# A change to a kernel

A Trainium2 kernel in raw Bass. Each change is traced through the code before it is run; then its result is given, and at the end why.

## The inputs

From the reference program:

~~~python
D_MODEL = 1024
BATCH = 1
SEQ = 256
DEPTH = 4
N_MIXERS = 3
N_A_LAYERS = (DEPTH + 2) // 3
N_B_LAYERS = (DEPTH + 1) // 3
N_C_LAYERS = DEPTH // 3
RMS_EPS = 1e-6
CONV_W = 3
NA_HEAD_DIM = 64
NA_HEADS = D_MODEL // NA_HEAD_DIM
GRID_W = 64
NA_MAX_ROWS = 8
NA_COLS = 16
NA_QCOLS = 16
NA_SPAN = NA_QCOLS + NA_COLS
HYENA_ORDER = 2
HYENA_BANDS = 16
HYENA_EMB = 1 + 2 * HYENA_BANDS
HYENA_FILTER_HIDDEN = 64
HYENA_DECAY_TARGET = 1e-2
HYENA_FAST_DECAY = 0.3
HYENA_SLOW_DECAY = 1.5
FFN_HIDDEN = ((8 * D_MODEL + 3 * 256 - 1) // (3 * 256)) * 256
DEPTH_2 = 1
N_META = 16
CHUNK = 128
META_PAD = (-N_META) % CHUNK
RET_HEADS = 8
RET_DK = 64
RET_DV = 128
RET_QK_W = RET_HEADS * RET_DK
RET_V_W = RET_HEADS * RET_DV
MLA_HEADS = 8
MLA_Q_RANK = 384
MLA_KV_RANK = 256
MLA_NOPE = 64
MLA_ROPE = 32
MLA_DV = 64
MLA_QK = MLA_NOPE + MLA_ROPE
D_FF = ((-(-8 * D_MODEL // 3) + 255) // 256) * 256
ROPE_BASE = 10000.0
GN_EPS = 1e-5
D_IN = int(sum(SPLIT_SIZES))
def setup_inputs(seed=0):
    out = dict(first_inputs(seed))
    for name, value in second_inputs(seed + 1).items():
        if name != "x":
            out[name + "_2"] = value
    return out
def setup_inputs(seed=0):
    import zlib
    import numpy as np
    out = dict(_drawn_inputs(seed))
    spreads = {}
    factors = {'b_q_norm_g': 8.0,
     'b_k_norm_g': 8.0,
     'b_rpb': 8.0,
     'c_short_b': 7.004,
     'c_f_b1': 8.0,
     'c_f_b2': 8.0,
     'c_f_freq': 8.0,
     'norm_mix_w_2': 8.0,
     'ret_gn_w_2': 8.0,
     'mla_q_norm_w_2': 8.0,
     'mla_kv_norm_w_2': 8.0,
     'norm_ffn_w_2': 7.53}
    for name, (base, spread) in spreads.items():
        noise = np.random.default_rng([zlib.crc32(name.encode()), seed]).standard_normal(out[name].shape)
        drawn = base * np.exp(spread * noise) if base else spread * noise
        out[name] = __import__('jax').numpy.asarray(drawn.astype(out[name].dtype))
    for name, factor in factors.items():
        out[name] = (out[name] * factor).astype(out[name].dtype)
    return out
~~~

## The kernel

This version passes the check below. Parts that the changes do not touch are left out, as marked.

~~~python
import math
from contextlib import ExitStack
import numpy as np
import concourse.bass as bass
from concourse import mybir
F32 = mybir.dt.float32
F32R = mybir.dt.float32r
ALU = mybir.AluOpType
ACT = mybir.ActivationFunctionType
AXX = mybir.AxisListType.X
P = 128
D = 1024
C = D // P
SEQ, META = 256, 16
L = SEQ + META
FF = 2816
FC = FF // P
DEPTH = 4
K8, K11 = 8, FC // 2
RING = 4
SLOT = K11 * P
EPS = 1e-6
GN_EPS = 1e-5
KINDS = ("conv", "attention", "hyena", "conv")
NH, HD, GW = 16, 64, 64
RH, RDK, RDV = 8, 64, 128
MH, NOPE, ROPE, MDV = 8, 64, 32, 64
MQK = NOPE + ROPE
QR, KR = 384, 256
JT = [(0, 128), (128, 128), (256, 16)]
QT = [(0, 128), (128, 128)]
EMB, FHID, NFFT = 33, 64, 2 * SEQ
# ... lines 33 to 53 left out
GRID_ROWS = SEQ // GW
# ... lines 55 to 58 left out
        self.name, self.n, self.k, self.p0, self.t0, self.b0 = name, panels, k, panel0, tile0, bank0
# ... lines 60 to 76 left out
PH, ORDER, PANELS = plan()
RTAB = {"center": 0, "rot": P, "cos": 2 * P, "sin": 2 * P + L}
NRTAB = 2 * P + 2 * L
RW = 512
ROFF = (2 * P, P, 0)
MTAB = {"rot": 0, "cos": P, "sin": P + L}
NMTAB = P + 2 * L
HC = 512
HJ = HC // P
YBASE = {"in0": 0, "in1": 8, "in2": 16, "in3": 24, "ret": 32, "mla": 40, "mrg": 44}
# ... lines 87 to 93 left out
class Chain:
    def __init__(self, eng, sem):
        self.eng, self.sem, self.n = eng, sem, 0
    def __call__(self, ins):
        self.n = self.n + 1
        ins.then_inc(self.sem, 1)
        self.eng.wait_ge(self.sem, self.n)
def build(nc, a, out):
    ctx = ExitStack()
    def sem(name):
        return ctx.enter_context(nc.semaphore(name))
    def sb(name, shape, dt=F32):
        return ctx.enter_context(nc.sbuf_tensor(name, shape, dt))
    def overlay(scope, parts):
        got = {}
        with ExitStack() as stage:
            for name, shape, dt in parts:
                got[name] = stage.enter_context(nc.sbuf_tensor(f"{scope}_{name}", shape, dt))
        return got
# ... lines 113 to 117 left out
    mlx = overlay("mlx", [("s", [P, 3, 2, L], F32), ("pt", [P, 2, 3, SEQ], F32)])
# ... lines 119 to 122 left out
    eps = sb("eps", [P, 2])
    sumsq = sb("sumsq", [P, L])
    square = sb("square", [P, 2, L])
    root = sb("root", [P, L])
    rinv = sb("rinv", [P, L])
    mean_sq = sb("mean_sq", [P, L])
    newton = sb("newton", [P, L])
    gate = sb("gate", [P, 2, L])
    silu = sb("silu", [P, 2, L])
    up = sb("up", [P, 2, L])
    hid = sb("hid", [P, 2, L])
    filt_hid = sb("filt_hid", [P, SEQ])
    bank = [ctx.enter_context(nc.psum_tensor(f"bank{i}", [P, 512], F32)) for i in range(8)]
# ... lines 136 to 141 left out
    at = overlay("att", Y + [("qkv", [P, 24, SEQ], F32), ("sq", [P, 4, SEQ], F32), ("km", [NH, SEQ], F32),
# ... lines 143 to 145 left out
                             ("pt", [P, 2, 4, P], F32), ("vt", [P, 8, 4, P], F32), ("mx", [P, 3, 4], F32),
                             ("sm", [P, 3, 4], F32), ("rs", [P, 3, 4], F32)])
    hy = overlay("hy", Y + [("z", [P, 24, SEQ], F32), ("rawz", [P, 2, SEQ + 2], F32),
                            ("H", [P, 2, 5, HC], F32), ("frY", [P, 4, HC], F32), ("t1", [P, HC], F32),
                            ("fdft", [P, 2, 2 * SEQ], F32), ("hdft", [P, 4 * P + 4], F32), ("idft", [P, 4, SEQ], F32),
                            ("decay", [P, 2, HC], F32), ("w3", [P, 2, HC], F32), ("inv", [P, 2, HJ], F32)]) | hyx
    rt_parts = Y + [("t", [P, 24, L], F32), ("yc", [P, RH, SEQ], F32), ("var", [P, RH, SEQ], F32),
                    ("ge", [P, SEQ + RH * RW], F32), ("sd", [P, 2, 3, SEQ], F32)]
    rt = overlay("ret", rt_parts + [("vt", [P, 3, D], F32), ("tab", [P, NRTAB], F32)])
    rx = overlay("rel", rt_parts + [("rel", [P, 2, RW], F32), ("e2", [P, 2, RW], F32), ("lg", [P, 2, RH], F32),
                                    ("dec", [P, 2, RH], F32)])
    RETY = [("retyh", [P, C, L], F32R), ("retyl", [P, C, L], F32R)]
    ML0 = RETY + [("yh", [P, 4, L], F32R), ("yl", [P, 4, L], F32R)]
    gate_rows = rt["ge"][:, 0:16 * SEQ].rearrange("p (j n) -> p j n", j=16)
    latents = rt["t"][:, 8:14, :]
# ... lines 161 to 174 stand in the diff
        return hy["frY"][:, 0:2, :] if n == 0 else hy["am"][:]
    def spectrum_bank(n, i):
        return bank[(0, 1, 2, 0, 2)[i] + (0 if n else 4)]
    def back_bank(u, j):
        return bank[j + (4 if u == 3 else 0)]
    def sum_bank(n):
        return bank[3 if n else 7]
    pair = gate[:].rearrange("p a b -> p (a b)")[:, 0:HC]
    middle = square[:].rearrange("p a b -> p (a b)")[0:1, 0:HC]
    mg = overlay("mrg", ML0 + [("yh2", [P, C, L], F32R), ("yl2", [P, C, L], F32R), ("r", [P, C, SEQ], F32)])
    def v(name, m=0):
        return vec[:, bass.ds(VEC[name] + m, 1)]
    def k_(name, n, rows=P):
        return con[0:rows, CON[name]:CON[name] + n]
    ident, ones = k_("ident", P), k_("ones", P)
    A = slice(META, L)
    B = slice(0, L)
    Q = slice(0, SEQ)
    def roped_cols(i):
        return A if i < 4 else B
    def latent_cols(g):
        return Q if g == 0 else B
    loaded = [sem(f"panel_loaded{i}") for i in range(RING)]
    start_loaded = sem("start_loaded")
    filt_loaded = sem("filt_loaded")
    panel_hi, panel_lo, panel_used = sem("panel_hi"), sem("panel_lo"), sem("panel_used")
    bank_free = sem("proj_bank_free")
    x_hi, x_lo = sem("x_hi"), sem("x_lo")
    norm_total, root_ready, rinv_ready = sem("norm_total"), sem("root_ready"), sem("rinv_ready")
    squared, sum_added = sem("squared"), sem("sum_added")
    gate_silu, hid_ready, hid_hi, hid_lo = sem("gate_silu"), sem("hid_ready"), sem("hid_hi"), sem("hid_lo")
    y_ready, y_hi, y_lo = sem("y_ready"), sem("y_hi"), sem("y_lo")
    dve_chain, act_chain, pool_chain = sem("dve_chain"), sem("act_chain"), sem("pool_chain")
    eps_set = sem("eps_set")
    filt_ps, filt_arg, filt_sin = sem("filt_ps"), sem("filt_arg"), sem("filt_sin")
    bias_loaded, bias_masked = sem("bias_loaded"), sem("bias_masked")
    na = {s: sem(f"na_{s}") for s in ("loaded", "squared", "sums", "k_root", "k_inv", "spread", "k_ready", "q_root",
                                      "q_ready", "vps", "vt", "scores", "biased", "exp", "p", "turned", "pt", "out")}
    hs = {s: sem(f"hy_{s}") for s in ("tables", "filter_in", "ws", "F", "ab", "abs", "am", "norm", "inv", "Hps", "even",
# ... lines 214 to 220 stand in the diff
    first_squares = sem("first_squares")
    conv_in, first_tap = sem("conv_in"), sem("first_tap")
    out_ready, stored = sem("out_ready"), sem("stored")
    SUMS = C + 1
    block = ctx.enter_context(nc.Block())
    ATT_V = [(PH["in1"].b0 + 16) % 4, (PH["in1"].b0 + 17) % 4]
    ATT_O = [(PH["in1"].b0 + 18) % 4, (PH["in1"].b0 + 19) % 4]
    GATE = PH["in_gate"]
    RET_Y = [bank[(GATE.b0 + 2) % 4], bank[(GATE.b0 + 3) % 4]]
    def gate_place(j):
        if j == 15:
            return 5, GATE.t0 + j + 4
        return (GATE.b0 + j % 2) % 4, GATE.t0 + j + (1 if j < 2 else 3)
# ... lines 234 to 242 left out
    def _(sp):
        sp.dma_start(x[:, :, A], a["xT"]).then_inc(start_loaded, 16)
        sp.dma_start(x[:, :, 0:META], a["metaT"]).then_inc(start_loaded, 16)
        sp.dma_start(vec[:], a["vec"]).then_inc(start_loaded, 16)
        sp.dma_start(con[:], a["con"]).then_inc(start_loaded, 16)
        sp.dma_start(filt_in[:], a["filt_in"]).then_inc(filt_loaded, 16)
        sp.dma_start(filt_w2[:], a["filt_w2"]).then_inc(filt_loaded, 16)
        def panels(ph, first, n):
            src, width = (a["w8"], K8 * P) if ph.k == K8 else (a["w11"], K11 * P)
            def one(i, j):
                p = ph.p0 + first + j + 4 * i
                slot = (ph.p0 + first + j) % RING
                if ph.p0 + first >= RING:
                    sp.wait_ge(panel_lo, p - RING + 1)
                sp.dma_start(raw[:, slot, 0:width], src[ph.block0 + first + j + 4 * i]).then_inc(loaded[slot], 16)
            if n >= 8:
                with sp.Fori(0, n // 4) as i:
                    for j in range(4):
                        one(i, j)
                for j in range(n % 4):
                    one(n // 4, j)
            else:
                for j in range(n):
                    one(0, j)
# ... lines 267 to 274 left out
        for name in ORDER:
# ... lines 276 to 279 left out
            elif name == "up0":
                panels(ph, 0, 8)
                sp.dma_start(at["tab"][:], a["att_tab"]).then_inc(na["loaded"], 16)
                for q in range(4):
                    panels(ph, 8 + 4 * q, 4)
                    sp.dma_start(at["bias"][:, 2 * q:2 * q + 2], a["bias"][:, 2 * q:2 * q + 2]).then_inc(bias_loaded, 16)
                panels(ph, 24, ph.n - 24)
            elif name == "in2":
                panels(ph, 0, 8)
                sp.wait_ge(panel_used, ph.p0)
                sp.dma_start(hy["fdft"][:], a["fdft"]).then_inc(hs["tables"], 16)
                sp.dma_start(hy["idft"][:], a["idft"]).then_inc(hs["tables"], 16)
                sp.dma_start(hy["hdft"][:], a["hdft"]).then_inc(hs["tables"], 16)
                filter_inputs(0)
                panels(ph, 8, 16)
            elif name == "out2":
                for n in range(1, 4):
                    if n == 2:
                        panels(ph, 0, 4)
                    sp.wait_ge(hs["ab"], 2 * n)
                    sp.wait_ge(hs["ws"], n)
                    filter_inputs(n)
                panels(ph, 4, 4)
            elif name == f"down{DEPTH - 1}":
                sp.wait_ge(panel_used, PH[f"up{DEPTH - 1}"].p0)
                sp.dma_start(rx["rel"][:], a["ret_rel"]).then_inc(re["loaded"], 16)
                sp.dma_start(rx["dec"][:], a["decays"].broadcast_to([P, 2, RH])).then_inc(re["loaded"], 16)
# ... lines 307 to 317 stand in the diff
                panels(ph, 0, ph.n)
        for m in range(C):
            sp.wait_ge(out_ready, m + 1)
            sp.dma_start(out[:, m, :], x[:, m, A]).then_inc(stored, 16)
        sp.wait_ge(stored, 16 * C)
    @block.tensor
    def _(pe):
        def panel(ph, i, j, hi, lo, cols, ready, place=None):
            slot = (ph.p0 + j) % RING
            pe.wait_ge(panel_lo, ph.p0 + j + 1 + 4 * i)
            if ph.name == "mla_out":
                groups = [(2 * j, range(4)), (2 * j + 1, range(4))]
            elif ph.k == K11:
                groups = [(j // 2, range(K11 * (j % 2), K11 * (j % 2) + K11))]
            else:
                groups = [(j, range(K8))]
            w = 0
            for tile, ks in groups:
                ps = bank[(ph.b0 + tile) % 4 if place is None else place[0]][:, 0:cols.stop - cols.start]
                if place is not None:
                    pe.wait_ge(bank_free, place[1])
                elif ph.k == K11 and j % 2 == 0:
                    pe.wait_ge(bank_free, ph.t0 + tile + 3 + 2 * i)
                elif ph.k == K8:
                    pe.wait_ge(bank_free, ph.t0 + tile + 1 + (8 if ph.name == "mla_out" else 4) * i)
# ... lines 343 to 353 left out
        def first_panels(ph, hi, lo, cols, ready, norm, norm_cols):
            for j in range(2):
                pe.wait_ge(panel_lo, ph.p0 + j + 1)
                pe.wait_ge(bank_free, ph.t0 + j + 1)
# ... lines 358 to 379 left out
        def product(name, hi, lo, cols, ready, norm=None):
# ... lines 381 to 405 left out
        def attention(norm):
            ph = PH["in1"]
            def tab(name, at0, n, rows=P):
                return at["tab"][0:rows, ATAB[name] + at0:ATAB[name] + at0 + n]
            def head_sums(m):
                pe.wait_ge(na["squared"], m + 1)
                if m < 8:
                    pe.matmul(bank[4][0:NH, 0:SEQ], tab("kind", NH * m, NH), at["sq"][:, m % 4, :], start=m == 0,
                              stop=m == 7).then_inc(na["sums"], 1)
# ... lines 415 to 436 left out
            def scores(u):
# ... lines 438 to 442 left out
                rows = slice(HD * (u % 2), HD * (u % 2) + HD)
# ... lines 444 to 459 left out
            def weigh_values(u):
# ... lines 461 to 465 left out
                rows = slice(HD * (u % 2), HD * (u % 2) + HD)
# ... lines 467 to 496 left out
        def hyena(norm):
            def filters(n):
# ... lines 499 to 503 left out
                for r in range(2):
                    if n >= 2:
                        pe.wait_ge(hs["Y"], 2 * (n - 2) + r + 1)
                    for part in range(2):
                        rows = slice(FHID * part, FHID * part + FHID)
# ... lines 509 to 520 left out
            def filter_spectra(n):
                for i, (part, r) in enumerate(((0, 0), (0, 1), (1, 0), (1, 1), (0, 0))):
                    if i >= 3:
                        pe.wait_ge(hs["even"], 2 * n + i - 2)
                    rows = slice(0, P if i < 4 else 1)
# ... lines 526 to 570 left out
            pe.wait_ge(bank_free, tiles_out(PH["in2"]))
# ... lines 572 to 615 left out
        def retention():
            panel(PH["in_mla"], 0, 0, xh, xl, A, None)
            pe.wait_ge(bank_free, tiles_out(PH["in_ret"]))
            pe.wait_ge(re["tab"], 16)
            rot = rt["tab"][:, RTAB["rot"]:RTAB["rot"] + P]
            centre = rt["tab"][:, RTAB["center"]:RTAB["center"] + P]
            for i in range(8):
                if i >= 2:
                    pe.wait_ge(re["roped"], i - 1)
                cols = roped_cols(i)
                pe.matmul(bank[4 + i % 2][:, 0:cols.stop - cols.start], rot, rt["t"][:, i, cols], start=True,
                          stop=True).then_inc(re["rot"], 1)
                if i >= 2:
                    pe.wait_ge(re["vt"], i - 1)
# ... lines 630 to 632 left out
                mm.then_inc(re["vps"], 1)
# ... lines 634 to 637 left out
            def scores(g):
                if g:
                    pe.wait_ge(re["sd"], 2 * g)
                    pe.wait_ge(re["var"], 2 * g)
                for d, r in ((0, 0), (1, 0), (0, 1), (1, 1), (0, 2), (1, 2)):
                    t0, tn = JT[r]
                    rows = slice(RDK * d, RDK * d + RDK)
                    ps = bank[6 + d][0:tn, Q] if r == 2 else bank[4 + d][:, SEQ * r:SEQ * r + SEQ]
                    mm = pe.matmul(ps, rt["t"][rows, 4 + g, t0:t0 + tn], rt["t"][rows, g, A], start=True, stop=True)
                mm.then_inc(re["scores"], 1)
            def outputs(h):
                pe.wait_ge(re["sd"], h + 1)
                if h >= 2:
                    pe.wait_ge(re["yc"], h - 1)
                for r, (t0, tn) in enumerate(JT):
                    mm = pe.matmul(RET_Y[h % 2][:, Q], rt["vt"][0:tn, r, h * P:(h + 1) * P],
                                   rt["sd"][0:tn, h % 2, r, :], start=r == 0, stop=r == 2)
                mm.then_inc(re["yps"], 1)
            def square_sums(g):
                if g:
                    pe.wait_ge(re["var"], 2 * g)
                for d in range(2):
# ... lines 660 to 701 stand in the diff
                h = t
                if h < MH:
                    if h:
                        pe.wait_ge(ms["k"], h)
                    for i in range(3):
                        mm = pe.matmul(bank[0][0:MQK, Q], ml["uq"][:, i, h * MQK:(h + 1) * MQK], latents[:, i, A],
                                       start=i == 0, stop=i == 2)
                    mm.then_inc(ms["qps"], 1)
                if t == 0:
                    gate_panel(15)
                if 2 <= t < 10:
                    if t == 2:
                        pe.wait_ge(y_lo, YBASE["ret"] + C)
                    ro = PH["ret_out"]
                    panel(ro, 0, t - 2, rt["yh"], rt["yl"], A, None, (5, ro.t0 + t + 2))
                if h < MH:
                    pe.wait_ge(ms["qraw"], h + 1)
                    if h:
                        pe.wait_ge(ms["q"], h)
                    pe.matmul(bank[1][0:MQK, Q], rot, ml["qraw"][0:MQK, :], start=True,
                              stop=True).then_inc(ms["rot"], 1)
                    for i in range(2):
                        mm = pe.matmul(bank[0][0:NOPE, B], ml["uk"][:, i, h * NOPE:(h + 1) * NOPE],
                                       latents[:, 3 + i, :], start=i == 0, stop=i == 1)
                    mm.then_inc(ms["kps"], 1)
                h = t - 4
                if 0 <= h < MH:
                    pe.wait_ge(ms["pt"], h + 1)
                    if h >= 2 and h % 2 == 0:
# ... lines 731 to 737 stand in the diff
                if 0 <= h < MH:
                    pe.wait_ge(ms["q"], h + 1)
                    pe.wait_ge(ms["k"], h + 1)
                    if h:
                        pe.wait_ge(ms["exp"], h)
                    for r, (t0, tn) in enumerate(QT):
                        mm = pe.matmul(bank[3 + r][0:tn, B], ml["q"][0:MQK, h % 2, t0:t0 + tn],
                                       ml["k"][0:MQK, h % 2, :], start=True, stop=True)
                    mm.then_inc(ms["scores"], 1)
                h = t - 3
                if 0 <= h < MH:
# ... lines 749 to 757 left out
            pe.wait_ge(y_lo, YBASE["mla"] + 4)
# ... lines 759 to 789 left out
    def steps(eng, ph, first, n, step, chain=None, per=0, ahead=4, loop=True):
# ... lines 791 to 813 left out
    def _(act):
        link = Chain(act, act_chain)
        def split_hi(ph, first, i, j, k):
            if k is None:
                return
            p = ph.p0 + first + j
            act.wait_ge(loaded[p % RING], 16 * (p // RING + 2) + 16 * i)
            act.wait_ge(panel_used, p + 1 + 4 * i)
            nc.scalar.copy(whi[:, p % RING, 0:k * P], raw[:, p % RING, 0:k * P]).then_inc(panel_hi, 1)
        def norm_root(norm, cols):
            act.wait_ge(norm_total, norm + 1)
            nc.scalar.activation(root[:, cols], bank[7][:, cols], ACT.Sqrt, bias=eps[:, 0:1],
                                 scale=1.0 / D).then_inc(root_ready, 1)
        def only_split(ph, first=0, n=None):
# ... lines 828 to 830 left out
        def residual_split(ph, gain, norm, cols):
            half = ph.k == K11
            def step(i, j, k):
                m = j // 2 + 2 * i if half else j + 4 * i
                if not half or j % 2:
                    act.wait_ge(bank_free, ph.t0 + m + 5)
                    if gain is not None:
                        nc.scalar.activation(xh[:, m, cols], x[:, m, cols], ACT.Identity,
                                             scale=v(gain[0], gain[1] + m)).then_inc(x_hi, 1)
# ... lines 840 to 846 left out
        def first_taps(ph, first, n):
            def step(i, j, k):
                m = j + 4 * i
                split_hi(ph, first, i, j, k)
                if ph.name == "in2":
                    act.wait_ge(bank_free, ph.t0 + j + 5 + 4 * i)
                    src, dst, bias = hy["rawz"][:, j % 2, 0:SEQ], hy["z"][:, m, :], v("c_bias", m)
                else:
                    act.wait_ge(conv_in, TAPS[ph.name] - (24 if ph.name == "in3" else 0) + j + 1 + 4 * i)
                    src, dst, bias = cm["cu"][:, j % 2, 0:SEQ], cm["cv"][:, m, :], 0.0
                nc.scalar.activation(dst, src, ACT.Identity, bias=bias,
                                     scale=conv_tap(ph.name, m)).then_inc(first_tap, 1)
# ... lines 859 to 880 left out
        def attention():
            ph = PH["in1"]
            def square(m):
# ... lines 884 to 886 left out
                nc.scalar.activation(at["sq"][:, m % 4, :], at["qkv"][:, m, :], ACT.Square,
                                     scale=HD ** -0.5).then_inc(na["squared"], 1)
            for m in range(16):
                split_hi(ph, 0, 0, m, K8)
                square(m)
                if m == 9:
                    act.wait_ge(na["sums"], 8)
                    nc.scalar.activation(at["kt"][:], bank[4][0:NH, 0:SEQ], ACT.Sqrt,
                                         bias=eps[0:NH, 0:1]).then_inc(na["k_root"], 1)
            for t in range(11):
                if t == 1:
                    act.wait_ge(na["sums"], 16)
                    nc.scalar.activation(at["qt"][:], bank[5][:, 0:2 * NH], ACT.Sqrt,
                                         bias=eps[:, 0:1]).then_inc(na["q_root"], 1)
# ... lines 901 to 903 left out
                if 0 <= c < 8:
                    act.wait_ge(na["vps"], c + 1)
                    nc.scalar.copy(at["vt"][:, c].rearrange("p a b -> p (a b)"), bank[7][:]).then_inc(na["vt"], 1)
                u = t - 1
                if 0 <= u < 8:
                    act.wait_ge(na["biased"], u + 1)
                    for i in range(4):
                        e = nc.scalar.activation(at["s"][:, u % 3, i, :], at["s"][:, u % 3, i, :], ACT.Exp,
                                                 bias=at["mx"][:, u % 3, i:i + 1], scale=-1.0,
# ... lines 913 to 915 left out
                if 0 <= u < 8:
# ... lines 917 to 919 left out
                    nc.scalar.copy(at["pt"][:, u % 2].rearrange("p a b -> p (a b)"), bank[6][:]).then_inc(na["pt"], 1)
        def hyena():
# ... lines 922 to 927 left out
            def even_parts(n):
# ... lines 929 to 934 left out
                nc.scalar.copy(middle, spectrum_bank(n, 4)[0:1, :]).then_inc(hs["middle"], 1)
            def edges(n):
# ... lines 937 to 941 left out
                nc.scalar.copy(H[0:1, 1, :], middle).then_inc(hs["H"], 1)
            def turned(u):
                act.wait_ge(hs["turned"], u + 1)
                nc.scalar.copy(hy["ut"][:, 0, :], bank[2][:])
                nc.scalar.copy(hy["ut"][:, 1, :], bank[3][:]).then_inc(hs["ut"], 1)
# ... lines 947 to 964 left out
        def decay(h):
# ... lines 966 to 968 left out
            nc.scalar.activation(rx["e2"][:, h % 2, :], rx["rel"][:, 1, :], ACT.Exp,
                                 scale=rx["lg"][:, 1, h:h + 1]).then_inc(re["e"], 1)
        def retention_in():
            ph = PH["in_ret"]
            only_split(ph, 0, 4)
            act.wait_ge(re["loaded"], 32)
            nc.scalar.activation(rx["lg"][:], rx["dec"][:], ACT.Exp).then_inc(re["lg"], 1)
# ... lines 976 to 978 left out
                decay(2 * g)
                decay(2 * g + 1)
                only_split(ph, 8 + 4 * g, 4)
        def retention():
            act.wait_ge(bank_free, tiles_out(PH["in_ret"]))
            act.wait_ge(re["E"], RH)
            for i in range(8):
                act.wait_ge(re["vps"], i + 1)
                nc.scalar.copy(rt["vt"][:, 0:2, i * P:(i + 1) * P],
                               bank[6 + i % 2][:, 0:2 * P].rearrange("p (a b) -> p a b", a=2))
                nc.scalar.copy(rt["vt"][0:JT[2][1], 2, i * P:(i + 1) * P],
# ... lines 990 to 995 stand in the diff
                split_hi(GATE, 0, 0, 3 * g, K8)
                split_hi(GATE, 0, 0, 3 * g + 1, K8)
                for h in (2 * g, 2 * g + 1):
                    act.wait_ge(re["yps"], h + 1)
                    if h >= 2:
                        act.wait_ge(re["vps2"], h - 1)
                    nc.scalar.activation(gate[:, h % 2, Q], RET_Y[h % 2][:, Q], ACT.Square).then_inc(re["squared"], 1)
                    nc.scalar.copy(rt["yc"][:, h, :], RET_Y[h % 2][:, Q]).then_inc(re["yc"], 1)
                split_hi(GATE, 0, 0, 3 * g + 2, K8)
                act.wait_ge(re["vps2"], 2 * g + 2)
                for h in (2 * g, 2 * g + 1):
                    nc.scalar.activation(rt["var"][:, h, :], bank[7][:, SEQ * (h % 2):SEQ * (h % 2) + SEQ], ACT.Identity,
                                         bias=eps[:, 1:2], scale=1.0 / RDV).then_inc(re["var"], 1)
                if g == 1:
                    var = rt["var"][:, 0:RH // 2, :]
                    act.wait_ge(re["var"], RH // 2)
                    link(nc.scalar.activation(var, var, ACT.Ln))
                    nc.scalar.activation(var, var, ACT.Exp, scale=-0.5).then_inc(re["rr"], 1)
        def latent():
# ... lines 1015 to 1047 stand in the diff
                    act.wait_ge(ms["qps"], h + 1)
                    if h:
                        act.wait_ge(ms["q"], h)
                    nc.scalar.copy(ml["qraw"][0:MQK, :], bank[0][0:MQK, Q]).then_inc(ms["qraw"], 1)
                    act.wait_ge(ms["kps"], h + 1)
                    if h >= 2:
                        act.wait_ge(ms["scores"], h - 1)
                    nc.scalar.copy(ml["k"][NOPE:MQK, h % 2, :], keys_roped[NOPE:MQK, 0, :])
                    nc.scalar.copy(ml["k"][0:NOPE, h % 2, :], bank[0][0:NOPE, B]).then_inc(ms["k"], 1)
                h = t - 3
                if 0 <= h < MH:
                    act.wait_ge(ms["turned"], h + 1)
# ... lines 1060 to 1063 left out
                    nc.scalar.copy(ml["pt"][:, h % 2, 1, :], bank[7][:, Q]).then_inc(ms["pt"], 1)
                h = t - 1
                if 0 <= h < MH:
# ... lines 1067 to 1069 left out
                    for r, (t0, tn) in enumerate(QT):
                        e = nc.scalar.activation(ml["s"][0:tn, h % 3, r, :], bank[3 + r][0:tn, B], ACT.Exp,
                                                 bias=ml["mx"][0:tn, h % 3, r:r + 1], scale=MQK ** -0.5,
# ... lines 1073 to 1079 left out
            act.wait_ge(bank_free, GATE.t0 + 16 + 4)
# ... lines 1081 to 1083 left out
        nc.scalar.activation(cm["cv"][:], x[:, :, A], ACT.Square).then_inc(first_squares, 1)
# ... lines 1085 to 1087 left out
        for p in range(RING):
            act.wait_ge(loaded[p], 16)
            nc.scalar.copy(whi[:, p, 0:K8 * P], raw[:, p, 0:K8 * P]).then_inc(panel_hi, 1)
# ... lines 1091 to 1120 left out
        for j in range(4):
            for u in range(2):
                m = 2 * j + u
                act.wait_ge(y_ready, YR["mrg"] + m + 1)
                nc.scalar.copy(mg["yh2"][:, m, A], hid[:, u, Q]).then_inc(y_hi, 1)
# ... lines 1126 to 1133 left out
    def _(pool):
        link = Chain(pool, pool_chain)
        pool.wait_ge(start_loaded, 64)
        def mask_bias():
            pool.wait_ge(bias_loaded, 64)
            pool.wait_ge(na["loaded"], 16)
            bias = at["bias"][:].rearrange("p u (i r) k -> p (u i) (r k)", i=2)
            mask = at["tab"][:, ATAB["mask"]:ATAB["mask"] + 2 * P]
            for h in range(NH):
                pool.wait_ge(panel_lo, PH["up0"].p0 + 26 + h)
                nc.gpsimd.tensor_tensor(bias[:, h], bias[:, h], mask, ALU.add).then_inc(bias_masked, 1)
# ... lines 1145 to 1148 left out
    def _(dve):
        link = Chain(dve, dve_chain)
        V = nc.vector
# ... lines 1152 to 1193 left out
        def scaled(ph, first, n, dst, keep=None):
# ... lines 1195 to 1267 left out
        def y_from_bank(bufs, c, ps, cols, y0, order=lambda ap: ap):
# ... lines 1269 to 1287 left out
                V.tensor_tensor(at["kr"][:], at["kr"][:], at["kt"][:], ALU.mult).then_inc(na["k_inv"], 1)
# ... lines 1289 to 1291 left out
                V.scalar_tensor_tensor(out=k, in0=k, scalar=at["gain"][:],
                                       in1=bank[6 + m // 2 % 2][:, SEQ * (m % 2):SEQ * (m % 2) + SEQ], op0=ALU.mult,
                                       op1=ALU.mult).then_inc(na["k_ready"], 1)
# ... lines 1295 to 1325 left out
            link(V.tensor_tensor(at["gain"][:], v("q_g"), v("k_g"), ALU.mult))
# ... lines 1327 to 1350 left out
        def hyena():
# ... lines 1352 to 1411 left out
            for n in range(4):
# ... lines 1413 to 1416 left out
                for f in range(2):
# ... lines 1418 to 1425 left out
                    V.tensor_tensor(Yv[:, 2 + f, :], Yv[:, 2 + f, :], hy["t1"][:], ALU.add).then_inc(hs["Y"], 1)
# ... lines 1427 to 1452 left out
        def retention():
# ... lines 1454 to 1466 left out
            dve.wait_ge(re["tab"], 16)
            cos, sin = (rt["tab"][:, RTAB[s]:RTAB[s] + L] for s in ("cos", "sin"))
            ph_mla = PH["in_mla"]
            latent_tile = scaled(ph_mla, 0, 6, lambda j, m: latents[:, m, A if m < QR // P else B])
            for i in range(8):
                dve.wait_ge(re["rot"], i + 1)
                cols = roped_cols(i)
                n = cols.stop - cols.start
                t = rt["t"][:, i, cols]
                V.tensor_tensor(t, t, cos[:, cols], ALU.mult)
                link(V.tensor_tensor(up[:, 0, 0:n], bank[4 + i % 2][:, 0:n], sin[:, cols], ALU.mult))
                V.tensor_tensor(t, t, up[:, 0, 0:n], ALU.add).then_inc(re["roped"], 1)
                dve.wait_ge(re["roped"], i + 1)
                if i < 6:
                    dve.wait_ge(re["vps"], i + 1)
# ... lines 1482 to 1487 stand in the diff
                        dve.wait_ge(re["yps"], h - 1)
                    for r, (t0, tn) in enumerate(JT):
                        d = h % 2
                        ps = bank[6 + d][0:tn, Q] if r == 2 else bank[4 + d][:, SEQ * r:SEQ * r + SEQ]
                        e = V.scalar_tensor_tensor(out=rt["sd"][0:tn, d, r, :], in0=ps, scalar=RDK ** -0.5,
                                                   in1=decay_of(h)[0:tn, ROFF[r]:ROFF[r] + SEQ],
                                                   op0=ALU.mult, op1=ALU.mult)
                    e.then_inc(re["sd"], 1)
# ... lines 1496 to 1502 stand in the diff
            dve.wait_ge(panel_used, GATE.p0 + j + 1)
            V.tensor_tensor(gate_rows[:, j, :], bank[gate_place(j)[0]][:, Q], rinv[:, A], ALU.mult).then_inc(bank_free, 1)
            split_lo(GATE, 0, 0, j, K8)
        def retention_out(h):
            dve.wait_ge(re["silu"], 8)
            dve.wait_ge(re["rr"], h // (RH // 2) + 1)
            link(V.tensor_tensor(up[:, 1, Q], rt["yc"][:, h, :], rt["var"][:, h, :], ALU.mult))
# ... lines 1510 to 1542 stand in the diff
            for t in range(MH + 5):
                h = t - 5
                if 0 <= h < MH and h % 2:
                    dve.wait_ge(ms["out"], h + 1)
                    y_from_bank(ml, h // 2, bank[2][:, Q], A, YBASE["mla"])
                h = t - 2
                if 0 <= h < MH:
                    dve.wait_ge(ms["exp"], h + 1)
                    link(V.reciprocal(ml["rs"][:, h % 3, :], ml["sm"][:, h % 3, :]))
                    for r, (t0, tn) in enumerate(QT):
                        s = ml["s"][0:tn, h % 3, r, :]
                        e = V.tensor_scalar(s, s, ml["rs"][0:tn, h % 3, r:r + 1], None, ALU.mult)
# ... lines 1555 to 1557 left out
                if 2 <= t < 10:
# ... lines 1559 to 1561 left out
                    V.tensor_tensor(mg["r"][:, j, :], bank[5][:, Q], gate_rows[:, j, :], ALU.mult).then_inc(bank_free, 1)
                    split_lo(ph_ro, 0, 0, j, K8)
                h = t
                if h < MH:
                    q = ml["q"][0:MQK, h % 2, :]
                    dve.wait_ge(ms["qraw"], h + 1)
                    if h >= 2:
                        dve.wait_ge(ms["scores"], h - 1)
                    V.tensor_tensor(q, ml["qraw"][0:MQK, :], cos[:, A], ALU.mult)
                    dve.wait_ge(ms["rot"], h + 1)
                    link(V.tensor_tensor(up[0:MQK, 0, Q], bank[1][0:MQK, Q], sin[:, A], ALU.mult))
                    V.tensor_tensor(q, q, up[0:MQK, 0, Q], ALU.add).then_inc(ms["q"], 1)
                h = t - 1
                if 0 <= h < MH:
                    dve.wait_ge(ms["scores"], h + 1)
# ... lines 1577 to 1582 left out
        V.memset(eps[:, 1:2], GN_EPS).then_inc(eps_set, 1)
        V.memset(gate[:, 0, 0:2], 0.0).then_inc(bank_free, 4)
# ... lines 1585 to 1593 left out
        def filter_argument(layer):
            dve.wait_ge(filt_ps, layer + 1)
            F_, S_ = slice(0, P), slice(0, SEQ)
            arg, turns, r = up[F_, 0, S_], up[F_, 1, S_], filt_x[:]
            bias = v(("f_b1", "f_b2")[layer])[F_, :]
# ... lines 1599 to 1630 left out
        for j in range(4):
            dve.wait_ge(panel_used, ph_mo.p0 + j + 1)
            for u in range(2):
                m = 2 * j + u
                V.tensor_tensor(up[:, u, Q], bank[(ph_mo.b0 + m) % 4][:, Q], gate_rows[:, 8 + m, :],
                                ALU.mult).then_inc(bank_free, 1)
                dve.wait_ge(bank_free, ph_mo.t0 + m + 5)
                V.tensor_tensor(hid[:, u, Q], up[:, u, Q], mg["r"][:, m, :], ALU.add).then_inc(y_ready, 1)
# ... lines 1639 to 1654 left out
def shape_constants():
# ... lines 1656 to 1667 left out
    for r in range(2):
# ... lines 1669 to 1671 left out
        c0 = np.clip(qc - 8, 0, GW - 16)[:, None]
        att[:, ATAB["mask"] + P * r:ATAB["mask"] + P * (r + 1)] = np.where((kc >= c0) & (kc < c0 + 16), 0, -1e30)
    def rope(rows, half, first):
        inv = (f(10000.0) ** (-np.arange(half, dtype=f) / f(half))).astype(f)
        ang = (np.arange(L, dtype=f)[:, None] * inv[None]).astype(f)
        cos, sin, rot = np.ones((P, L), f), np.zeros((P, L), f), np.zeros((P, P), f)
# ... lines 1678 to 1685 left out
    ret = np.zeros((P, NRTAB), f)
    ret[:, 0:P] = np.eye(P) - 1.0 / P
    rot, cos, sin = rope(P, RDK // 2, 0)
# ... lines 1689 to 1693 left out
    mla = np.zeros((P, NMTAB), f)
    rot, cos, sin = rope(MQK, ROPE // 2, NOPE)
# ... lines 1696 to 1723 left out
def lay_out(w):
    cols = lambda t: t.reshape(-1, P).T
# ... lines 1726 to 1732 left out
    def add(ts):
# ... lines 1734 to 1766 left out
    con, att_tab, ret_tab, ret_rel, mla_tab, fdft, hdft, idft, zT, decay = shape_constants()
    q = P * np.arange(2)[:, None] + np.arange(P)[None]
    k = np.array(WINDOW)[q // QB][:, :, None] + np.arange(P)
    rows = k % GRID_ROWS - (q % GRID_ROWS)[:, :, None] + 7
    near = np.clip(k // GRID_ROWS - (q // GRID_ROWS)[:, :, None] + 15, 0, 30)
    heads = [4 * (u // 2) + u % 2 + 2 * n for u in range(8) for n in range(2)]
    bias = w["b_rpb"][0][heads][:, rows, near].reshape(8, 2, 2, P, P).transpose(3, 0, 1, 2, 4).reshape(P, 8, 4, P)
# ... lines 1774 to 1794 left out
~~~

## The check

Each version is built for the chip and then run in the instruction-level simulator with its race detector on. The run must end, and the outputs must be finite and agree with the reference within bounds. A version can fail by a data race, a semaphore race, a deadlock, NaN or inf, wrong values, a read of memory that it has not written, or a refusal by the build. The simulator fills memory that was never written with NaN and refuses most reads of bytes that still belong to an earlier tile.

## Change 1, to the kernel above

~~~diff
--- before.py
+++ after.py
@@ -161,14 +161,20 @@
     keys_roped = rt["t"][:, 14:16, :]
     def decay_of(h):
         return rt["ge"][:, SEQ + RW * h:SEQ + RW * h + RW]
-    lat = overlay("lat", RETY + [("sq", [P, 3, L], F32), ("rr", [P, 2, L], F32), ("ms", [P, L], F32), ("nw", [P, L], F32)])
-    ml = overlay("mla", ML0 + [("c", [P, 6, L], F32), ("kr", [P, 2, L], F32), ("vt", [P, 3, MH * MDV], F32),
-                               ("q", [P, 2, SEQ], F32), ("pad", [P, 8 * L - 3 * MH * MDV - 2 * SEQ], F32),
+    def flat(t):
+        return t[:].rearrange("p a b -> p (a b)")[:, 0:MH * MDV]
+    mla_vt = [flat(silu), flat(square), flat(gate)]
+    latent_sq = [silu[:, 0, :], silu[:, 1, :], square[:, 0, :], square[:, 1, :], gate[:, 0, :]]
+    latent_rr = [sumsq, root]
+    uv = [rt["t"][:, 4 * i:4 * i + 2, :].rearrange("p a b -> p (a b)")[:, 0:MH * MDV] for i in range(2)]
+    ml = overlay("mla", ML0 + [("c", [P, 6, L], F32), ("kr", [P, 2, L], F32),
+                               ("q", [P, 2, SEQ], F32), ("pad", [P, 8 * L - 2 * SEQ], F32),
                                ("res", [P, C, SEQ], F32), ("qraw", [P, SEQ], F32), ("k", [P, 2, L], F32),
                                ("mx", [P, 3, 2], F32), ("sm", [P, 3, 2], F32), ("rs", [P, 3, 2], F32),
                                ("pad2", [P, RH * SEQ - SEQ - 2 * L - 18], F32), ("g", [P, 16, SEQ], F32),
                                ("uq", [P, 3, MH * MQK], F32), ("uk", [P, 2, MH * NOPE], F32),
-                               ("uv", [P, 2, MH * MDV], F32), ("tab", [P, NMTAB], F32)]) | mlx
+                               ("pad3", [P, SEQ + RH * RW + 6 * SEQ + 3 * D - 16 * SEQ - 3 * MH * MQK - 2 * MH * NOPE],
+                                F32), ("tab", [P, NMTAB], F32)]) | mlx
     def filter_parts(n):
         return [hy["H"][:, 1, 2 * p:2 * p + 2, :] if n == 0 else hy["ab"][:, p] for p in range(2)]
     def magnitudes(n):
@@ -214,7 +220,7 @@
                                       "middle", "wings", "H", "turned", "ut", "U", "Y", "back", "z")}
     re = {s: sem(f"ret_{s}") for s in ("loaded", "tab", "lg", "e", "E", "silu", "rot", "roped", "vps", "vt", "scores",
                                        "sd", "yps", "squared", "yc", "vps2", "var", "rr")}
-    ms = {s: sem(f"mla_{s}") for s in ("loaded", "squared", "sums", "rr", "normed", "krot", "kr", "vps", "vt",
+    ms = {s: sem(f"mla_{s}") for s in ("loaded", "tab", "uv", "squared", "sums", "ln", "mean", "rr", "normed", "krot", "kr", "vps", "vt",
                                        "qps", "qraw", "rot", "q", "kps", "k", "scores", "max", "exp", "p",
                                        "turned", "pt", "out")}
     gate_on = sem("gate_on")
@@ -307,11 +313,18 @@
                 sp.dma_start(rt["tab"][:], a["ret_tab"]).then_inc(re["tab"], 16)
                 panels(ph, 0, ph.n)
             elif name == "in_gate":
-                panels(ph, 0, ph.n)
+                panels(ph, 0, 4)
+                sp.wait_ge(re["vps"], 8)
+                sp.wait_ge(re["roped"], 8)
+                sp.dma_start(ml["tab"][:], a["mla_tab"]).then_inc(ms["tab"], 16)
+                panels(ph, 4, 4)
+                panels(ph, 8, 3)
+                sp.wait_ge(re["scores"], 2)
+                for i in range(2):
+                    sp.dma_start(uv[i], a["uv"][:, i, :]).then_inc(ms["uv"], 16)
+                panels(ph, 11, 5)
                 sp.wait_ge(re["yps"], RH)
                 sp.wait_ge(re["sd"], RH)
-                sp.dma_start(ml["tab"][:], a["mla_tab"]).then_inc(ms["loaded"], 16)
-                sp.dma_start(ml["uv"][:], a["uv"]).then_inc(ms["loaded"], 16)
                 sp.dma_start(ml["uq"][:], a["uq"]).then_inc(ms["loaded"], 16)
                 sp.dma_start(ml["uk"][:], a["uk"]).then_inc(ms["loaded"], 16)
             else:
@@ -660,42 +673,51 @@
                     pe.wait_ge(re["squared"], 2 * g + d + 1)
                     pe.matmul(bank[7][:, SEQ * d:SEQ * d + SEQ], ones, gate[:, d, Q], start=True,
                               stop=True).then_inc(re["vps2"], 1)
+            def latent_sums(g, c0, cn):
+                for i in range(cn):
+                    pe.wait_ge(ms["squared"], c0 + i + 1)
+                    mm = pe.matmul(RET_Y[g][:, latent_cols(g)], ones, latent_sq[c0 + i][:, latent_cols(g)], start=i == 0,
+                                   stop=i == cn - 1)
+                mm.then_inc(ms["sums"], 1)
             for g in range(RH // 2):
                 gate_panel(3 * g)
                 if g == 0:
                     pe.wait_ge(re["roped"], 8)
                     pe.wait_ge(re["vt"], 8)
                     pe.wait_ge(bank_free, tiles_out(PH["in_mla"]))
+                    latent_sums(0, 0, QR // P)
+                    latent_sums(1, QR // P, KR // P)
+                if g == 2:
+                    pe.wait_ge(ms["kr"], 1)
                 scores(g)
                 gate_panel(3 * g + 1)
+                if g == 0:
+                    pe.wait_ge(ms["ln"], 2)
+                    pe.wait_ge(ms["mean"], 2)
                 outputs(2 * g)
                 outputs(2 * g + 1)
                 gate_panel(3 * g + 2)
                 square_sums(g)
+                if g == 1:
+                    pe.wait_ge(ms["tab"], 16)
+                    pe.matmul(bank[6][0:MQK, B], ml["tab"][0:MQK, MTAB["rot"]:MTAB["rot"] + MQK], latents[0:MQK, 5, :],
+                              start=True, stop=True).then_inc(ms["krot"], 1)
         def latent():
             rot = ml["tab"][0:MQK, MTAB["rot"]:MTAB["rot"] + MQK]
             def gate_panel(j):
                 panel(GATE, 0, j, xh, xl, A, None, gate_place(j))
-            def squares_sum(g, cn):
-                pe.wait_ge(ms["squared"], g + 1)
-                cols = latent_cols(g)
-                for i in range(cn):
-                    mm = pe.matmul(bank[4 + g][:, cols], ones, lat["sq"][:, i, cols], start=i == 0, stop=i == cn - 1)
-                mm.then_inc(ms["sums"], 1)
             gate_panel(12)
-            squares_sum(0, QR // P)
+            pe.wait_ge(ms["uv"], 32)
+            pe.wait_ge(ms["normed"], 1)
+            pe.wait_ge(re["sd"], RH)
+            for r, (t0, tn) in enumerate(JT):
+                for i in range(2):
+                    mm = pe.matmul(bank[4 + r][0:tn, :], latents[:, 3 + i, t0:t0 + tn], uv[i], start=i == 0, stop=i == 1)
+                mm.then_inc(ms["vps"], 1)
             gate_panel(13)
-            squares_sum(1, KR // P)
-            pe.wait_ge(ms["loaded"], 64)
-            pe.matmul(bank[6][0:MQK, B], rot, latents[0:MQK, 5, :], start=True, stop=True).then_inc(ms["krot"], 1)
             gate_panel(14)
             pe.wait_ge(ms["normed"], 2)
-            pe.wait_ge(ms["kr"], 1)
-            for r, (t0, tn) in enumerate(JT):
-                for i in range(2):
-                    mm = pe.matmul(bank[4 + r][0:tn, :], latents[:, 3 + i, t0:t0 + tn], ml["uv"][:, i, :],
-                                   start=i == 0, stop=i == 1)
-                mm.then_inc(ms["vps"], 1)
+            pe.wait_ge(ms["loaded"], 32)
             pe.wait_ge(bank_free, GATE.t0 + 15 + 4)
             pe.wait_ge(ms["vt"], 3)
             for t in range(MH + 4):
@@ -731,7 +753,7 @@
                         pe.wait_ge(y_lo, YBASE["mla"] + h // 2)
                     rows = slice(MDV * (h % 2), MDV * (h % 2) + MDV)
                     for r, (t0, tn) in enumerate(JT):
-                        mm = pe.matmul(bank[2][rows, Q], ml["vt"][0:tn, r, h * MDV:(h + 1) * MDV],
+                        mm = pe.matmul(bank[2][rows, Q], mla_vt[r][0:tn, h * MDV:(h + 1) * MDV],
                                        ml["pt"][0:tn, h % 2, r, :], start=r == 0, stop=r == 2)
                     mm.then_inc(ms["out"], 1)
                 h = t - 1
@@ -990,6 +1012,19 @@
                                bank[6 + i % 2][0:JT[2][1], 2 * P:3 * P]).then_inc(re["vt"], 1)
                 if i < 6:
                     split_hi(PH["in_mla"], 0, i // 4, i % 4, K8)
+                if 2 <= i < 7:
+                    c, cols = i - 2, latent_cols(0 if i - 2 < QR // P else 1)
+                    act.wait_ge(bank_free, PH["in_mla"].t0 + c + 5)
+                    nc.scalar.activation(latent_sq[c][:, cols], latents[:, c, A if c < QR // P else B],
+                                         ACT.Square).then_inc(ms["squared"], 1)
+            for g, cn in ((0, QR // P), (1, KR // P)):
+                act.wait_ge(ms["sums"], g + 1)
+                nc.scalar.activation(latent_rr[g][:, latent_cols(g)], RET_Y[g][:, latent_cols(g)], ACT.Ln,
+                                     bias=eps[:, 0:1], scale=1.0 / (cn * P)).then_inc(ms["ln"], 1)
+            act.wait_ge(ms["ln"], 2)
+            for g in (1, 0):
+                rr = latent_rr[g][:, latent_cols(g)]
+                nc.scalar.activation(rr, rr, ACT.Exp, scale=-0.5).then_inc(ms["rr"], 1)
             for m in range(8):
                 nc.scalar.activation(rt["t"][:, 16 + m, A], rt["t"][:, 16 + m, A], ACT.Silu).then_inc(re["silu"], 1)
             for g in range(RH // 2):
@@ -1015,33 +1050,18 @@
             act.wait_ge(re["scores"], RH // 2)
             act.wait_ge(bank_free, tiles_out(PH["in_mla"]))
             split_hi(GATE, 0, 0, 12, K8)
-            groups = ((0, QR // P), (QR // P, KR // P))
-            for g, (c0, cn) in enumerate(groups):
-                if g:
-                    act.wait_ge(ms["sums"], 1)
-                nc.scalar.activation(lat["sq"][:, 0:cn, latent_cols(g)],
-                                     latents[:, c0:c0 + cn, A if g == 0 else B], ACT.Square).then_inc(ms["squared"], 1)
-            split_hi(GATE, 0, 0, 13, K8)
             var = rt["var"][:, RH // 2:RH, :]
             act.wait_ge(re["var"], RH)
             link(nc.scalar.activation(var, var, ACT.Ln))
-            for g in (1, 0):
-                act.wait_ge(ms["sums"], g + 1)
-                cols, cn = latent_cols(g), groups[g][1]
-                link(nc.scalar.activation(lat["rr"][:, g, cols], bank[4 + g][:, cols], ACT.Ln, bias=eps[:, 0:1],
-                                          scale=1.0 / (cn * P)))
-            for g in (1, 0):
-                rr = lat["rr"][:, g, latent_cols(g)]
-                nc.scalar.activation(rr, rr, ACT.Exp, scale=-0.5).then_inc(ms["rr"], 1)
             nc.scalar.activation(var, var, ACT.Exp, scale=-0.5).then_inc(re["rr"], 1)
+            for r, (t0, tn) in enumerate(JT):
+                act.wait_ge(ms["vps"], r + 1)
+                nc.scalar.copy(mla_vt[r][0:tn, :], bank[4 + r][0:tn, :]).then_inc(ms["vt"], 1)
+            split_hi(GATE, 0, 0, 13, K8)
             split_hi(GATE, 0, 0, 14, K8)
             g8 = gate_rows[:, 0:8, :]
             act.wait_ge(bank_free, GATE.t0 + 8 + 4)
             nc.scalar.activation(g8, g8, ACT.Sigmoid).then_inc(gate_on, 1)
-            act.wait_ge(y_lo, YBASE["ret"] + RH)
-            for r, (t0, tn) in enumerate(JT):
-                act.wait_ge(ms["vps"], r + 1)
-                nc.scalar.copy(ml["vt"][0:tn, r, :], bank[4 + r][0:tn, :]).then_inc(ms["vt"], 1)
             for t in range(MH + 3):
                 h = t
                 if h < MH:
@@ -1482,6 +1502,13 @@
                     latent_tile(i // 4, i % 4, K8)
             for g in range(RH // 2):
                 gate_tile(3 * g)
+                if g == 0:
+                    for n, (cn, mean) in enumerate(((QR // P, mean_sq[:, Q]), (KR // P, newton[:, B]))):
+                        dve.wait_ge(ms["sums"], n + 1)
+                        V.tensor_scalar(mean, RET_Y[n][:, latent_cols(n)], 1.0 / (cn * P), EPS, ALU.mult,
+                                        ALU.add).then_inc(ms["mean"], 1)
+                if g == 2:
+                    key_rope()
                 dve.wait_ge(re["scores"], g + 1)
                 for h in (2 * g, 2 * g + 1):
                     if h >= 2:
@@ -1496,7 +1523,9 @@
                 dve.wait_ge(re["sd"], 2 * g + 2)
                 gate_tile(3 * g + 1)
                 gate_tile(3 * g + 2)
-                if g >= 2:
+                if g < 2:
+                    latent_norm(1 - g)
+                else:
                     retention_out(2 * g - 4)
                     retention_out(2 * g - 3)
         def gate_tile(j):
@@ -1510,33 +1539,33 @@
             link(V.scalar_tensor_tensor(out=hid[:, h % 2, Q], in0=up[:, 1, Q], scalar=v("gn_w", h),
                                         in1=rt["t"][:, 16 + h, A], op0=ALU.mult, op1=ALU.mult))
             y_from_bank(rt, h, hid[:, h % 2, Q], A, YBASE["ret"])
-        def latent():
-            gate_tile(12)
-            gate_tile(13)
-            groups = ((0, QR // P, "q_norm"), (QR // P, KR // P, "kv_norm"))
-            for n, g in enumerate((1, 0)):
-                c0, cn, gain = groups[g]
-                dve.wait_ge(ms["rr"], n + 1)
-                cols = latent_cols(g)
-                rr, mean, nw = lat["rr"][:, g, cols], lat["ms"][:, cols], lat["nw"][:, cols]
-                link(V.tensor_scalar(mean, bank[4 + g][:, cols], 1.0 / (cn * P), EPS, ALU.mult, ALU.add))
-                link(V.scalar_tensor_tensor(out=nw, in0=mean, scalar=-0.5, in1=rr, op0=ALU.mult, op1=ALU.mult))
-                link(V.tensor_tensor(nw, nw, rr, ALU.mult))
-                link(V.scalar_tensor_tensor(out=rr, in0=nw, scalar=1.5, in1=rr, op0=ALU.add, op1=ALU.mult))
-                for i in range(cn):
-                    c = latents[:, c0 + i, A if g == 0 else B]
-                    e = V.scalar_tensor_tensor(out=c, in0=c, scalar=v(gain, i), in1=rr, op0=ALU.mult, op1=ALU.mult)
-                e.then_inc(ms["normed"], 1)
-                if n == 0:
-                    gate_tile(14)
+        def latent_norm(g):
+            dve.wait_ge(ms["rr"], 2 - g)
+            dve.wait_ge(ms["mean"], 2)
+            c0, cn, gain = ((0, QR // P, "q_norm"), (QR // P, KR // P, "kv_norm"))[g]
+            cols = latent_cols(g)
+            rr, mean, nw = latent_rr[g][:, cols], (mean_sq, newton)[g][:, cols], up[:, 0, cols]
+            link(V.scalar_tensor_tensor(out=nw, in0=mean, scalar=-0.5, in1=rr, op0=ALU.mult, op1=ALU.mult))
+            link(V.tensor_tensor(nw, nw, rr, ALU.mult))
+            link(V.scalar_tensor_tensor(out=rr, in0=nw, scalar=1.5, in1=rr, op0=ALU.add, op1=ALU.mult))
+            for i in range(cn):
+                c = latents[:, c0 + i, A if g == 0 else B]
+                e = V.scalar_tensor_tensor(out=c, in0=c, scalar=v(gain, i), in1=rr, op0=ALU.mult, op1=ALU.mult)
+            e.then_inc(ms["normed"], 1)
+        def key_rope():
             cos, sin = (ml["tab"][0:MQK, MTAB[s]:MTAB[s] + L] for s in ("cos", "sin"))
             rope = slice(NOPE, MQK)
-            dve.wait_ge(ms["loaded"], 64)
+            dve.wait_ge(ms["tab"], 16)
             dve.wait_ge(ms["krot"], 1)
             kr = keys_roped[rope, 0, :]
             V.tensor_tensor(kr, latents[rope, 5, :], cos[rope, :], ALU.mult)
             link(V.tensor_tensor(up[rope, 0, :], bank[6][rope, B], sin[rope, :], ALU.mult))
             V.tensor_tensor(kr, kr, up[rope, 0, :], ALU.add).then_inc(ms["kr"], 1)
+        def latent():
+            cos, sin = (ml["tab"][0:MQK, MTAB[s]:MTAB[s] + L] for s in ("cos", "sin"))
+            gate_tile(12)
+            gate_tile(13)
+            gate_tile(14)
             for h in range(RH // 2, RH):
                 retention_out(h)
             ph_ro = PH["ret_out"]
~~~

### Trace

1. Hunks in order.
 - Overlays: `lat` goes. `mla_vt` views silu/square/gate, `latent_sq` five rows of them, `latent_rr` sumsq/root, `uv` views `rt["t"]` tiles 0-1 and 4-5. `ml` loses vt and uv and gains `pad3`.
 - Semaphores tab, uv, ln, mean are added.
 - SP: `in_gate` panels split 4/4/3/5, with the tab and uv DMAs in between.
 - PE: `latent_sums` into `RET_Y`, krot at g==1, a kr wait at g==2, V products earlier in `latent`, `mla_vt` in the value matmul.
 - ACT: squares, Ln and Exp move into `retention`; V copies move earlier; the `y_lo` wait goes.
 - DVE: means at g==0, `latent_norm`, `key_rope` at g==2.

2. Layout. Is `ml["tab"]` at the bytes of `rt["tab"]`? ML0 is 24L, c+kr 8L, q+pad 8L: 40L, matching 16L of Y (its size is left out; the old sum assumes it too) plus 24L of t. res covers yc; qraw+k+mx/sm/rs+pad2 cover var. Then g 4096, uq 2304, uk 1024, and pad3 = 256+4096+1536+3072-4096-2304-1024 = 1536, giving 8960. In rt, ge 4352 + sd 1536 + vt 3072 = 8960. The column sums match, and 672 columns fit in 800.

3. Early tab DMA. Who still reads the retention table? PE rot and centre feed the loop ending in re["rot"] and re["vps"]; DVE cos/sin end in re["roped"]. SP waits `re["vps"], 8` and `re["roped"], 8`. No later printed read of that table exists.

4. Does SP stall the ring? `split_hi(ph, j)` splits panel j+4, so the first PE loop needs only gate panels 0-3, loaded before the wait. Panels 4-7 are first needed by `split_hi(GATE,0,0,0)`, after that loop. Panels 8-10 need gate_tile(1..3). The wait `re["scores"], 2` needs gate_panel(3) and the sd and var values of g=0, which use panels up to 6. ACT at g=1 splits 7, 8, 9, all loaded. Panels 11-15 follow scores(1). The waits yps and sd come after panel 15. No cycle.

5. uv into live tiles? Tiles 0,1 are q and 4,5 are k of g=0,1, read by `rt["t"][rows, 4 + g]` and `rt["t"][rows, g]`. Each scores(g) increments once, on its last matmul, and matmuls complete in program order as the Trainium skill's TensorE page states. Value 2 frees all four. PE waits uv 32, the full total of two DMAs. `ml["yh"]`/`yl` alias these tiles but are written after ms["out"], well after the V products.

6. Squares. At i=2, c=0 goes to silu[:,0,Q]; i=4 to square[:,0,Q]; i=6, c=4 to gate[:,0,B]. Each waits `in_mla.t0 + c + 5`, the tile c evacuation, which DVE does at its iteration c without needing ACT past it. PE waits squared per tile, so every column read is written. Later ACT writes Square into gate, but only after it has waited sums 2. The earlier users of the scratch lie before tiles_out(in_ret); sumsq and root were consumed by the norm that produced rinv, and rinv is untouched.

7. RET_Y bank sharing. ACT Ln and DVE `tensor_scalar` both read RET_Y[n] after sums. The PSUM page lists a ScalarE read beside a VectorE read of one bank as a collision. Can they overlap? DVE first runs gate_tile(0), which ends with `split_lo(GATE, 0, 0, 0, K8)`. Its body is left out, but a low part needs `whi`, produced by `split_hi(GATE, 0, 0, 0, K8)`, which ACT issues after both Ln and after its own `ms["ln"], 2` wait. On that dependence the DVE read comes after the Ln reads. PE overwrites the banks only after `ln` 2 and `mean` 2.

8. Norm order. Exp runs g=1 first, so rr 1 is kv. At loop g=0, `latent_norm(1)` waits rr 1 and uses newton[:, B]; at g=1, `latent_norm(0)` waits rr 2 and uses mean_sq[:, Q]. These agree with the mean writes, and the mean wait covers the DVE read-after-write. normed 1 is kv, which is what the V matmuls need; normed 2 is q, needed by qps. nw is up[:,0], chained; retention_out uses up[:,1].

9. krot in bank 6. scores(1) left r==2 in bank 6. Before krot, PE ran outputs(3), which waits sd 4, so DVE has read it. The table has arrived by tab 16. At g==2 PE issues gate_panel(6), then waits kr; DVE does gate_tile(6), then key_rope. No circular wait, and scores(2) cannot overwrite bank 6 early. Operands start at partition 64 on both SBUF inputs. keys_roped tile 14 was a V tile, freed by vps.

10. V products in banks 4-6. sd 8 frees the scores banks; gate 15 and ret_out use bank 5 only after `ms["vt"], 3`. Copies land in silu, square, gate: gate was last read by square_sums, and ACT has waited vps2 8. No printed line writes the three again before the value matmuls; the left-out lines of the step loop are not judged. Row count 16 for r=2 agrees between writer and reader.

11. Removed `y_lo` wait on ACT. It once protected the var bytes too: qraw covers var head 0, and k covers columns 256-800, heads 1 to 3. Does ACT now overwrite them before retention_out(0..3)? ACT waits qps; PE issues qps after `bank_free, GATE.t0 + 15 + 4`, meaning gate_tile(14). DVE issues that in latent, after retention_out(3), whose var read is linked. Closed without the old wait. q now lies on tiles 16-17, read by retention_out(0) and (1) and rewritten by the same DVE much later. var heads 4-7 are not covered.

12. Tail deadlock. PE: 12, V products, 13, 14. ACT: split 12, var Ln/Exp, V copies, split 13, 14. DVE: tiles 12, 13, 14, then retention_out(4) with rr 2. split 12 needs ret_out panel 0, loaded after yps 8, already met. uq/uk wait is 32 for two DMAs.

13. Weighing: no fault is left open. The riskiest accesses are the paired RET_Y reads, closed by `split_lo(GATE, 0, 0, j, K8)` behind ACT's `split_hi`, and the qraw/k writes, closed by `pe.wait_ge(bank_free, GATE.t0 + 15 + 4)`. The forecast is that the version passes, with the left-out helper lines the remaining doubt.

Verdict before the run: it passes the check (chance of passing: 83 in 100).

### Result

The version failed with a data race.

~~~text
PsumBankConflict: PSUM bank conflict (core 0): Activation READ(bank0) and the earlier DVE READ(bank0) both use PSUM bank 0, partitions 0-31, and nothing orders them: the earlier instruction is DVE instruction #1579 and engine Activation is only synchronized with DVE instructions through #1576.
Prior Instruction I-14381 : DVE TensorScalarPtr wait:S[mla_sums]>=1 out=[dt.float32@mean_sq_set:[[272, 128], [1, 256]]] in=[dt.float32@bank0_set:[[512, 128], [1, 256]], 0.0026041666666666665, 0.000001] op0=AluOpType.mult reverse0=False op1=AluOpType.add reverse1=False apply_transpose=False is_tensor_scalar_addr=False is_scalar_tensor_tensor=False is_tensor_tensor_scan=False negate_second_output=False  update:S[mla_mean]++1
Current Instruction I-10278 : ACT Activation wait:S[mla_sums]>=1 out=[dt.float32@sumsq_set:[[272, 128], [1, 256]]] in=[dt.float32@bank0_set:[[512, 128], [1, 256]], dt.float32@eps_set:[[2, 128], [1, 1]], 0.0026041666666666665, 0] func=ActivationFunctionType.Ln  update:S[mla_ln]++1
~~~

## Trying a fix

The message names two reads of bank 0 on partitions 0-31: the earlier DVE `tensor_scalar` that writes `mean_sq`, and the current Activation Ln that writes `sumsq`. Both wait only for `ms["sums"]` at 1, so PE's matmul releases both. Activation knows DVE through #1576, while the read is #1579. The added loop with `dve.wait_ge(ms["sums"], n + 1)` set this off. Step 7 saw the pair but relied on a left-out `split_lo` body; the report shows that no such order held. The PSUM page of the Trainium skill counts two engines' reads of one bank and quadrant as a collision. A repair that keeps both reads must order them for both values of `n`. Making DVE follow `ms["ln"]` needs no new semaphore and adds no DVE wait ahead of Ln, which ACT's later splits follow.

~~~diff
--- before.py
+++ after.py
@@ -1506,4 +1506,5 @@
                     for n, (cn, mean) in enumerate(((QR // P, mean_sq[:, Q]), (KR // P, newton[:, B]))):
                         dve.wait_ge(ms["sums"], n + 1)
+                        dve.wait_ge(ms["ln"], n + 1)
                         V.tensor_scalar(mean, RET_Y[n][:, latent_cols(n)], 1.0 / (cn * P), EPS, ALU.mult,
                                         ALU.add).then_inc(ms["mean"], 1)
~~~

Each Ln increments `ms["ln"]` on completion, in the order n = 0, 1, so each DVE mean now follows the Ln on its own bank. Ln needs only PE's sums and earlier DVE tiles, so no cycle arises; PE already waits for `ln` 2 and `mean` 2 before reusing the banks. The remaining risk is a second fault behind the first, in the early table and `uv` loads or in the silu, square and gate rows used by left-out lines. Chance of passing: 72 in 100.

The patched version passed the check.

The pass confirms that `ms["ln"]`, `n + 1` orders both `RET_Y` pairs, though the `n = 1` pair was not tested alone; the patched version was not run on a chip. The patch cures the fault. It gives up the freedom of a mean to run ahead of the Ln on its own bank. DVE's kept `sums` wait and PE's `ms["ln"], 2` are now implied by `ln` and `mean`, so either could go.

## Why change 1 failed

The Trainium skill's PSUM page gives the rule: a ScalarE read and a VectorE read of one bank and quadrant in flight together raise PSUM_COLLISION, and colliding reads mostly return wrong data. A chip would be harmed whenever the two overlap (not run).

Before the change DVE first did `dve.wait_ge(ms["rr"], n + 1)`, and ACT raised `rr` only after its Ln. The change moved the mean ahead of that wait.

The trace in hindsight. Step 7 named the very pair and cited the right rule, then closed it on an inferred wait while saying that the body of `split_lo` was not printed. The message refutes that order: it names the mean as the earlier of the two reads and says that nothing orders them.

No printed wait ordered the two reads: `dve.wait_ge(ms["sums"], n + 1)` on one side, `act.wait_ge(ms["sums"], g + 1)` on the other, and the `rr` wait no longer ahead of the mean but behind it, in `latent_norm`. Step 11, which asked what the removed `y_lo` wait had protected, should have asked the same of it. Step 13 then rested the pass on the same inference.

To carry over. When a change moves a PSUM access ahead of the wait that ordered it after another engine's access to the same bank and quadrant, look for a printed wait, direct or through a third engine, that still orders the two. A shared producer semaphore orders neither, and two reads collide as well.
